# A change to a kernel

A Trainium2 kernel in Tile for eight cores. Each change is traced through the code before it is run; then its result is given, and at the end why.

## The inputs

From the reference program:

~~~python
D_MODEL = 1024
BATCH = 1
SEQ = 256
DEPTH = 2
FOX_HEADS = 8
FOX_HEAD_DIM = 64
FOX_WIDTH = FOX_HEADS * FOX_HEAD_DIM
Q_BLOCK = 128
CONV_CHANNELS = D_MODEL // 2
CONV_WIDTH = 31
MLSTM_HEADS = 8
MLSTM_HEAD_DIM = 128
MLSTM_WIDTH = MLSTM_HEADS * MLSTM_HEAD_DIM
MLSTM_CONV_WIDTH = 4
MLSTM_CHUNK = 64
D_FF = 2816
N_EXPERTS = 8
TOP_K = 2
D_FF_EXPERT = 3584
EPS = 1e-6
IN0_WIDTH = 3 * FOX_WIDTH + FOX_HEADS + 2 * CONV_CHANNELS
IN1_WIDTH = 3 * MLSTM_WIDTH + 2 * MLSTM_HEADS
kernel_name = "fox_conformer_mlstm_moe_hybrid"
_drawn_inputs = setup_float32
def setup_float32(seed: int = 0) -> dict:
    key = jax.random.key(0)
    ks = iter(jax.random.split(key, 32))
    def nrm(shape, scale):
        return jax.random.normal(next(ks), shape, jnp.float32) * scale
    def gain(n):
        return 1.0 + nrm((n,), 0.02)
    D = D_MODEL
    return {
        "x": nrm((BATCH, SEQ, D), 1.0),
        "l0_norm1_g": gain(D),
        "l0_w_in": nrm((D, IN0_WIDTH), D ** -0.5),
        "l0_b_f": 2.0 + nrm((FOX_HEADS,), 0.5),
        "l0_dw_w": nrm((CONV_WIDTH, CONV_CHANNELS), CONV_WIDTH ** -0.5),
        "l0_dw_b": nrm((CONV_CHANNELS,), 0.02),
        "l0_cln_g": gain(CONV_CHANNELS),
        "l0_cln_b": nrm((CONV_CHANNELS,), 0.02),
        "l0_w_out": nrm((FOX_WIDTH + CONV_CHANNELS, D), (FOX_WIDTH + CONV_CHANNELS) ** -0.5),
        "l0_norm2_g": gain(D),
        "l0_w_gate": nrm((D, D_FF), D ** -0.5),
        "l0_w_up": nrm((D, D_FF), D ** -0.5),
        "l0_w_down": nrm((D_FF, D), D_FF ** -0.5),
        "l1_norm1_g": gain(D),
        "l1_w_in": nrm((D, IN1_WIDTH), D ** -0.5),
        "l1_b_i": nrm((MLSTM_HEADS,), 0.1),
        "l1_b_f": 3.0 + nrm((MLSTM_HEADS,), 0.5),
        "l1_conv_w": nrm((MLSTM_CONV_WIDTH, MLSTM_WIDTH), MLSTM_CONV_WIDTH ** -0.5),
        "l1_conv_b": nrm((MLSTM_WIDTH,), 0.02),
        "l1_wq_head": nrm((MLSTM_HEADS, MLSTM_HEAD_DIM, MLSTM_HEAD_DIM), MLSTM_HEAD_DIM ** -0.5),
        "l1_wk_head": nrm((MLSTM_HEADS, MLSTM_HEAD_DIM, MLSTM_HEAD_DIM), MLSTM_HEAD_DIM ** -0.5),
        "l1_hnorm_g": gain(MLSTM_WIDTH),
        "l1_w_out": nrm((MLSTM_WIDTH, D), MLSTM_WIDTH ** -0.5),
        "l1_norm2_g": gain(D),
        "l1_router": nrm((D, N_EXPERTS), D ** -0.5),
        "l1_e_gate": nrm((N_EXPERTS, D, D_FF_EXPERT), D ** -0.5),
        "l1_e_up": nrm((N_EXPERTS, D, D_FF_EXPERT), D ** -0.5),
        "l1_e_down": nrm((N_EXPERTS, D_FF_EXPERT, D), D_FF_EXPERT ** -0.5),
        "final_norm_g": gain(D),
    }
def setup_float32(seed=0):
    import zlib
    import numpy as np
    out = dict(_drawn_inputs(seed))
    spreads = {}
    factors = {'l1_b_i': 64.0,
     'l1_hnorm_g': 2.86,
     'final_norm_g': 7.426,
     'l0_cln_b': 2.674,
     'l1_norm2_g': 6.124}
    for name, (base, spread) in spreads.items():
        noise = np.random.default_rng([zlib.crc32(name.encode()), seed]).standard_normal(out[name].shape)
        drawn = base * np.exp(spread * noise) if base else spread * noise
        out[name] = __import__('jax').numpy.asarray(drawn.astype(out[name].dtype))
    for name, factor in factors.items():
        out[name] = (out[name] * factor).astype(out[name].dtype)
    return out
def setup_inputs():
    return {k: jnp.asarray(v).astype(jnp.bfloat16) for k, v in setup_float32(0).items()}
~~~

## The kernel

This version passes the check below. Parts that the changes do not touch are left out, as marked.

~~~python
import numpy as np
import concourse.bass as bass
import concourse.tile as tile
from concourse import mybir
AF = mybir.ActivationFunctionType
ALU = mybir.AluOpType
AX = mybir.AxisListType
BF, FH, F32, U16 = mybir.dt.bfloat16, mybir.dt.float16, mybir.dt.float32, mybir.dt.uint16
C8 = ("core_a", "core_b", "hbm")
GROUPS = [list(range(8))]
EPS = 1e-6
NEG = -1.0e30
TIERS = (80, 96, 128, 256)
NT = len(TIERS) - 1
def input_shard_spec():
    col, row, vec = (None, C8), (C8, None), (C8,)
    ex = (C8, None, None)
    return {
        "l0_b_f": vec, "l0_dw_w": col, "l0_dw_b": vec, "l0_cln_g": vec, "l0_cln_b": vec,
        "l0_norm2_g": vec, "l1_norm1_g": vec,
        "l0_w_out": col, "l0_w_gate": col, "l0_w_up": col, "l0_w_down": row,
        "l1_b_i": vec, "l1_b_f": vec, "l1_conv_w": col, "l1_conv_b": vec,
        "l1_wq_head": ex, "l1_wk_head": ex, "l1_hnorm_g": vec, "l1_w_out": col,
        "l1_router": row, "l1_e_gate": ex, "l1_e_up": ex, "l1_e_down": ex,
    }
def _consts(nc):
    p = np.arange(128)
    sel4 = np.stack([(p // 16) % 4 == q for q in range(4)])
    return (nc.inline_tensor(np.arange(256, dtype=np.float16)[None], name="iotac"),
            nc.inline_tensor(sel4.astype(np.float16), name="sel4c"),
            nc.inline_tensor(np.eye(8, dtype=np.float32), name="eye8"),
            nc.inline_tensor(((np.arange(16)[:, None] % 2 == 0) == (p[None] >= 64)).astype(np.float32) / 512, name="o512c"))
def kernel(tc, ins, outs):
    nc = tc.nc
    mm = nc.tensor.matmul
    V, S, G = nc.vector, nc.scalar, nc.gpsimd
    SYNC = mybir.DependencyInfo(mybir.DependencyClass.Sync, mybir.DependencyReason.DATA)
    out = outs[0]
    x = ins["x"][0]
    pid = nc.sync.partition_id()
    kiota, ksel4, k8, ko512 = _consts(nc)
    with tc.sbuf_pool(name="sb", bufs=1) as sb, tc.sbuf_pool(name="tmp", bufs=1) as tp, \
            tc.sbuf_pool(name="ew", bufs=7) as ew, tc.psum_pool(name="ps", bufs=4) as pp:
        def T(shape, dt, name, **kw):
            return sb.tile(shape, dt, name=name, **kw)
        def T4(shape, dt, name):
            return sb.tile(shape, dt, name=name, tag="g4k", bufs=5)
        def K1(name):
            return tp.tile([128, 256], F32, name=name, tag="t1k", bufs=8)
        def KH(name):
            return tp.tile([128, 256], FH, name=name, tag="t1h", bufs=6)
        def t_(shape, name, dt=F32):
            return tp.tile(shape, dt, name=name)
        def PS(name, dt=F32, tag="A", bufs=None):
            return pp.tile([128, 512 if dt == F32 else 1024], dt, name=name, tag=tag, bufs=bufs or (4 if tag == "A" else 3))
        def after(i, anchor):
            tc.add_manual_dep(i.ins, anchor.ins.name, SYNC, reason="order")
            return i
        def split(col, name, scale=1.0):
            h = tp.tile([128, 2, col.shape[1]], FH, name=name)
            if scale == 1.0:
                V.tensor_copy(h[:, 0, :], col)
                V.tensor_tensor(h[:, 1, :], col, h[:, 0, :], op=ALU.subtract)
            else:
                V.tensor_scalar(h[:, 0, :], col, scale, None, op0=ALU.mult)
                V.scalar_tensor_tensor(h[:, 1, :], col, scale, h[:, 0, :], op0=ALU.mult, op1=ALU.subtract)
            return h
        def bc(h, part, j):
            return h[:, part, j:j + 1].to_broadcast([128, 128])
        S.preload_act_table_set("natural_log_exp_and_others")
# ... lines 71 to 74 left out
        c16 = T([128, 128], FH, "c16")
        ident = c16[:]
        G.memset(ident, 0.0)
        G.affine_select(out=ident, in_=ident, compare_op=ALU.not_equal, fill=1.0, base=0,
                        pattern=[[-1, 128]], channel_multiplier=1)
# ... lines 80 to 82 left out
        G.affine_select(out=u16, in_=u16, compare_op=ALU.is_ge, fill=0.0, base=0,
                        pattern=[[1, 128]], channel_multiplier=-1)
        zz = T4([128, 512], BF, "zz")
        V.memset(zz[:], 0.0)
        dwr = T([16, 128], BF, "dwr")
        V.memset(dwr[:], 0.0)
        cv = T([128, 14], BF, "cv")
        cf = T([128, 14], F32, "cf")
        V.memset(cv[:], 0.0)
        win0 = ins["l0_w_in"][:, :].rearrange("(k p) c -> p k c", p=128)
        wa = T([128, 8, 4, 64], BF, "wa")
        wv = T([128, 8, 65], BF, "wv")
        for i, off in enumerate((512, 2056, 0, 1544)):
            nc.sync.dma_start(out=wa[:, :, i, :], in_=win0[:, :, bass.ds(pid * 64 + off, 64)])
        nc.sync.dma_start(out=wv[:, :, 0:64], in_=win0[:, :, bass.ds(pid * 64 + 1024, 64)])
        nc.sync.dma_start(out=wv[:, :, 64:65], in_=win0[:, :, bass.ds(pid + 1536, 1)])
        gr = T([16, 128], BF, "gr")
        for i, n in enumerate(("l0_norm1_g", "l1_norm2_g")):
            nc.scalar.dma_start(out=gr[8 * i:8 * i + 8, :], in_=ins[n][:].rearrange("(k p) -> k p", p=128))
        for i in range(2):
            n = 16 - i
            nc.gpsimd.dma_start(out=dwr[0:n, 64 - 64 * i:128 - 64 * i], in_=ins["l0_dw_w"][:, :][i:31:2, :])
        U2 = T([128, 288], FH, "U2")
        G.memset(U2[:], 0.0)
        B0F, DWB, CLG, CLB, BI, BF1, CB1, HNG, G2O, GF, GM = range(11)
        nc.gpsimd.dma_start(out=cv[:, B0F:B0F + 1], in_=ins["l0_b_f"][:].partition_broadcast(128))
        for c, n in ((DWB, "l0_dw_b"), (CLG, "l0_cln_g"), (CLB, "l0_cln_b")):
            for h in range(2):
                nc.gpsimd.dma_start(out=cv[64 * h:64 * h + 64, c:c + 1], in_=ins[n][:].unsqueeze(1))
        cwr = T([4, 128], BF, "cwr")
        iota = T([128, 256], FH, "iota")
        rt = T([128, 8], BF, "rt")
        gf4 = T([4, 256], BF, "gf4")
        sel4 = T([4, 128], FH, "sel4")
        U1 = T([128, 259], FH, "U1")
        G.memset(U1[:, 0:3], 0.0)
        wo0 = T([128, 8, 128], BF, "wo0")
        wg = T([128, 8, 352], BF, "wg")
        wu = T([128, 8, 352], BF, "wu")
        wd = T([128, 3, 1024], BF, "wd")
        w1 = T([128, 8, 386], BF, "w1")
        wif = T([128, 8, 16], BF, "wif")
        wqk = T([128, 2, 128], BF, "wqk")
        wo1 = T([128, 8, 128], BF, "wo1")
        oh = T([128, 8], F32, "oh")
        wor = ins["l0_w_out"][:, :].rearrange("(h r p) c -> h p r c", h=2, p=64)
        win1 = ins["l1_w_in"][:, :].rearrange("(k p) c -> p k c", p=128)
        wgr, wur = (ins[n][:, :].rearrange("(k p) c -> p k c", p=128) for n in ("l0_w_gate", "l0_w_up"))
        bulk = []
        def item(us, dst, src):
            bulk.append((us, dst, src))
        item(0.06, cv[:, GF:GF + 1], ins["l0_norm2_g"][:].unsqueeze(1))
        for h in range(2):
            item(0.73, wo0[64 * h:64 * h + 64, :, :], wor[h])
        smalls = []
        def small(us, dst, src):
            smalls.append((us, dst, src))
        for c, n in ((CB1, "l1_conv_b"), (HNG, "l1_hnorm_g"), (GM, "l1_norm1_g")):
# ... lines 141 to 154 left out
        for m in range(2):
            item(0.8, wd[:, m, :], ins["l0_w_down"][128 * m:128 * m + 128, :])
        item(0.6, wd[0:96, 2, :], ins["l0_w_down"][256:352, :])
        item(1.46, wo1[:], ins["l1_w_out"][:, :].rearrange("(r p) c -> p r c", p=128))
        for i, o in ((1, 0), (0, 130), (2, 258)):
            item(1.46, w1[:, :, o:o + 128], win1[:, :, bass.ds(pid * 128 + 1024 * i, 128)])
        item(0.45, wif[:], win1[:, :, 3072:3088])
        item(0.18, wqk[:, 0, :], ins["l1_wq_head"][0])
        item(0.18, wqk[:, 1, :], ins["l1_wk_head"][0])
        item(0.06, oh[:], k8[bass.ds(pid, 1), :].to_broadcast([128, 8]))
        NCH, FC, NB = 14, 256, 7
        MC = FC // 128
        eg = ins["l1_e_gate"][0].rearrange("(k p) f -> p k f", p=128)
        eu = ins["l1_e_up"][0].rearrange("(k p) f -> p k f", p=128)
        ed = ins["l1_e_down"][0].rearrange("(m p) d -> p m d", p=128)
        chunks = []
        def queue_chunk(c, t=None):
            t = t or [ew.tile([128, 8, FC], BF, name="ewg"), ew.tile([128, 8, FC], BF, name="ewu"),
                 ew.tile([128, MC, 1024], BF, name="ewd")]
            f = slice(c * FC, (c + 1) * FC)
            for d, s in ((t[0], eg[:, :, f]), (t[1], eu[:, :, f])):
                for k in (0, 4):
                    item(0.8, d[:, k:k + 4, :], s[:, k:k + 4, :])
            for m in range(MC):
                item(0.8, t[2][:, m, :], ed[:, c * MC + m, :])
            chunks.append(t)
        for c in range(NB):
            queue_chunk(c)
        def pump(us, anchor=None):
            while bulk and us > 0:
                n, d, s = bulk.pop(0)
                us -= n
                i = nc.sync.dma_start(out=d, in_=s)
                if anchor is not None:
                    after(i, anchor)
        pump(8.0)
        wps = PS("wps", tag="W", bufs=1)
        def warm(n, anchor=None, cols=256):
            for _ in range(n):
                i = mm(wps[:, 0:cols], zz[:, 0:128], zz[:, 0:cols], start=True, stop=True)
                if anchor is not None:
                    after(i, anchor)
        warm(6, cols=512)
        epsc = T([128, 2], F32, "epsc")
        V.memset(epsc[:, 0:1], EPS)
        V.memset(epsc[:, 1:2], 1.0)
        eps, one_c = epsc[:, 0:1], epsc[:, 1:2]
        qs = T([128, 1], F32, "qs")
        V.memset(qs[:], 1.0)
        V.memset(qs[0:64, :], 0.125)
        onesr = T([128, 256], F32, "onesr")
        G.memset(onesr[:], 1.0)
        o512 = T([16, 128], F32, "o512")
        nc.gpsimd.dma_start(out=o512[:], in_=ko512[:, :])
        ysel = T([128, 2], FH, "ysel")
        V.memset(ysel[:], 0.0)
# ... lines 211 to 238 left out
        X3 = bufB[:].bitcast(FH).rearrange("p r (j f) -> p r j f", j=2)
        fin = fint[:]
        shared = [bufA[:], bufB[:], stR[:], st1R[:], st2R[:], fint[:]]
        with tc.collective(replica_groups=GROUPS, shared_outs=shared, sems=11) as cc:
            sems = iter(cc.sems)
            def exchange(dst, src, **kw):
                s = next(sems)
                n = cc.remote_dma_broadcast_einops(dst, src, remote_sem=s, **kw)
                cc.wait_inc(s, n, acquire=[dst])
            def lnexp(dst, ss, n, scale=-0.5):
                S.activation(dst, ss, AF.Ln, bias=eps[0:ss.shape[0]], scale=1.0 / n)
                S.activation(dst, dst, AF.Exp, scale=scale)
# ... lines 251 to 284 left out
            DW = T4([128, 16, 64], FH, "DW")
# ... lines 286 to 315 left out
            y16 = tp.tile([128, 128], FH, name="y16")
            yq = tp.tile([128, 128], BF, name="yq")
            V.tensor_scalar(y16[hi], py[hi, 0:128], cf[hi, DWB:DWB + 1], None, op0=ALU.add)
            V.tensor_scalar(y16[lo], py[hi, 128:256], cf[hi, DWB:DWB + 1], None, op0=ALU.add)
            a_y = S.activation(yq[:], y16[:], AF.Square)
            pst = PS("pst")
            mm(pst[0:2, 0:128], ysel[:], y16[:], start=True, stop=True)
            mm(pst[0:2, 128:256], ysel[:], yq[:], start=True, stop=True)
            st = T([2, 256], F32, "st", tag="row")
            a0 = V.tensor_copy(st[:], pst[0:2, 0:256])
            exchange(stR[:], st[:], repeat="R o f -> S (R o) f")
            pump(5.0, a0)
            pay1 = T([128, 256], FH, "pay1")
            pms = PS("pms", tag="B")
            mm(pms[:, 0:256], o512[:], stR[:], start=True, stop=True)
            HT = lambda n, dt=F32: tp.tile([128, 128], dt, name=n)
            var, dy, yn, sy = HT("var"), HT("dy", FH), HT("yn"), HT("sy")
            S.activation(var[:], pms[:, 0:128], AF.Square)
            V.tensor_tensor(dy[:], y16[:], pms[:, 0:128], op=ALU.subtract)
            V.tensor_tensor(var[:], pms[:, 128:256], var[:], op=ALU.subtract)
            V.tensor_scalar(var[:], var[:], 0.0, None, op0=ALU.max)
            lnexp(var[:], var[:], 1.0)
            V.tensor_tensor(yn[:], dy[:], var[:], op=ALU.mult)
            S.activation(sy[:], yn[:], AF.Exp, bias=cf[:, NLB:NLB + 1], scale=cf[:, NLG:NLG + 1])
            S.activation(sy[:], sy[:], AF.Ln, bias=one_c)
            S.activation(sy[:], sy[:], AF.Exp, scale=-1.0)
# ... lines 342 to 369 left out
            P = T([128, 3, 128], FH, "P")
            PT = T([128, 3, 128], FH, "PT")
# ... lines 372 to 399 left out
            def send_stats(xo, dst, name):
                sq = tp.tile([128, 256], BF, name=name + "q")
                S.activation(sq[:], xo[:], AF.Square)
                pr = PS(name + "p", tag="B")
                mm(pr[0:1, 0:256], ones16[:, 0:1], sq[:], start=True, stop=True)
                row = T([1, 256], F32, name + "w", tag="row")
                a = S.copy(row[:], pr[0:1, 0:256])
                exchange(dst, row[:], repeat="R o f -> S (R o) f")
                return a
            def recv_stats(src, name):
                pr = PS(name + "s", tag="B")
                mm(pr[:, 0:256], o8[:], src, start=True, stop=True)
                r = K1(name + "r")
                lnexp(r[:], pr[:, 0:256], 1024)
                return r
            px1 = PS("px1")
            for r in range(8):
                mm(px1[:, 0:256], wo0[:, r, :], cat[:, r, :], start=r == 0, stop=r == 7)
            pay2 = T([128, 256], FH, "pay2")
            a2 = V.scalar_tensor_tensor(pay2[:], px1[:, 0:256], cf[:, GF:GF + 1], xTg[:], op0=ALU.mult, op1=ALU.add)
            x1o = T([128, 256], F32, "x1o")
            V.tensor_tensor(x1o[:], px1[:, 0:256], xTo[:], op=ALU.add)
            exchange(X1, pay2[:], repeat="R p f -> S p R f")
            warm(14, a2)
            pump(0.8, a2)
            a2 = send_stats(x1o, st1R[:], "n1")
            pump(9.0, a2)
            after(V.tensor_copy(cf[:, BI:GM + 1], cv[:, BI:GM + 1]), a2)
            V.tensor_scalar(cf[:, 11:12], cf[:, CB1:CB1 + 1], -1.0, None, op0=ALU.mult)
            x1g = T([128, 256], F32, "x1g", tag="xTg")
            G.tensor_scalar(x1g[:], x1o[:], cf[:, GM:GM + 1], None, op0=ALU.mult)
            r1 = None
            act = T([128, 3, 256], FH, "act")
            for m in range(3):
                w = 128 if m < 2 else 96
                pg, pu = PS("pg"), PS("pu")
                for k in range(8):
                    mm(pg[0:w, 0:256], wg[:, k, 128 * m:128 * m + w], X1[:, k, :], start=k == 0, stop=k == 7)
                for k in range(8):
                    mm(pu[0:w, 0:256], wu[:, k, 128 * m:128 * m + w], X1[:, k, :], start=k == 0, stop=k == 7)
# ... lines 440 to 478 left out
            Wx = T([128, 8, 144], FH, "Wx")
            after(G.tensor_copy(Wx[:, :, 0:128], wo1[:]), a2)
            pwr3 = pwr[:, 0:64].rearrange("p (r e) -> p r e", r=8)
            V.tensor_copy(Wx[:, :, 128:136], pwr3)
            V.tensor_tensor(Wx[:, :, 136:144], pwr3, Wx[:, :, 128:136], op=ALU.subtract)
            pcw = PS("pcw", tag="B")
            mm(pcw[:, 0:4], cwr[:], ident[0:4, 0:4], start=True, stop=True)
            cwc = T([128, 4], F32, "cwc")
            V.tensor_copy(cwc[:], pcw[:, 0:4])
            pidv = nc.vector.partition_id()
            for i in range(2):
                after(V.tensor_copy(w1[:, :, 128 + i:129 + i], wif[:, :, bass.ds(pidv + 8 * i, 1)]), a3)
            DW1 = T([128, 4, 128], FH, "DW1")
            G.tensor_tensor(DW1[:], ident.unsqueeze(1).to_broadcast([128, 4, 128]),
                            cwc[:].unsqueeze(2).to_broadcast([128, 4, 128]), op=ALU.mult)
            px2 = PS("px2")
            for r in range(8):
                mm(px2[:, 0:256], ident, rv3[:, r, :], start=r == 0, stop=r == 7)
            pay4 = T([128, 256], FH, "pay4")
            a4 = V.scalar_tensor_tensor(pay4[:], px2[:, 0:256], cf[:, GM:GM + 1], x1g[:], op0=ALU.mult, op1=ALU.add)
            x2o = T([128, 256], F32, "x2o")
            V.tensor_tensor(x2o[:], px2[:, 0:256], x1o[:], op=ALU.add)
            exchange(X2, pay4[:], repeat="R p f -> S p R f")
            warm(14, a4)
            pump(0.8, a4)
            a4 = send_stats(x2o, st2R[:], "n2")
            pump(11.0, a4)
            pvi, pu1, po1 = PS("pvi"), PS("pu1"), PS("po1")
            for j in range(2):
                for k in range(8):
                    mm(pvi[:, 130 * j:130 * j + 130], X2[:, k, 128 * j:128 * j + 128], w1[:, k, 0:130], start=k == 0, stop=k == 7)
            for k in range(8):
                mm(pu1[:, 0:256], w1[:, k, 130:258], X2[:, k, :], start=k == 0, stop=k == 7)
# ... lines 512 to 573 left out
            nM = tp.tile([128, 3, 128], F32, name="nM")
# ... lines 575 to 577 left out
            Ew = tp.tile([128, 3, 128], FH, name="Ew")
            S.activation(Ew[:, 0:2, :], nM[:, 0:2, :], AF.Exp, bias=gc[:, 0:1])
            S.activation(Ew[:, 2, :], nM[:, 2, :], AF.Exp, bias=gc[:, 1:2])
            FM = K1("FM")
# ... lines 582 to 591 left out
            x2h = tp.tile([128, 2, 256], FH, name="x2h")
# ... lines 593 to 603 left out
            W = T([128, 3, 128], FH, "W")
# ... lines 605 to 611 left out
            V.tensor_tensor(tt[:], pn[:, 0:256], eo[:], op=ALU.mult)
            den = K1("den")
            S.activation(den[:], pq[:, 0:256], AF.Abs)
            tq = tp.tile([128, 256], BF, name="tq")
            S.activation(tq[:], tt[:], AF.Square)
            V.tensor_tensor(den[:], den[:], FM[:], op=ALU.max)
            V.scalar_tensor_tensor(den[:], den[:], EPS, den[:], op0=ALU.mult, op1=ALU.mult)
            phs = PS("phs", tag="A")
            mm(phs[:, 0:256], ones16, tq[:], start=True, stop=True)
            V.scalar_tensor_tensor(den[:], phs[:, 0:256], 1.0 / 128, den[:], op0=ALU.mult, op1=ALU.add)
            S.activation(den[:], den[:], AF.Ln)
            S.activation(den[:], den[:], AF.Exp, scale=-0.5)
            pay5 = T([128, 256], FH, "pay5")
            a5 = V.scalar_tensor_tensor(pay5[:], tt[:], cf[:, HNG:HNG + 1], den[:], op0=ALU.mult, op1=ALU.mult)
            exchange(HC, pay5[:], repeat="R p f -> S p R f")
            pump(2.0, a5)
            warm(14, a5)
            pay6 = T([128, 2, 146], U16, "pay6")
            p6 = pay6[:, :, 128:146].bitcast(F32)
            xjk = t_([128, 128], "xjk", BF)
            for j in range(2):
                for r in range(8):
                    mm(px3[:, 144 * j:144 * j + 144], HC[:, r, 128 * j:128 * j + 128], Wx[:, r, :], start=False, stop=r == 7 and j == 1)
            for j in range(2):
                S.activation(xjk[:], px3[:, 144 * j:144 * j + 128], AF.Square, accum_out=p6[:, j, 8:9])
            px3v = px3[:, 0:288].rearrange("p (j c) -> p j c", j=2)
            V.tensor_copy(pay6[:, :, 0:128].bitcast(FH), px3v[:, :, 0:128])
            lsh = t_([128, 2, 8], "lsh")
            V.tensor_copy(lsh[:], px3v[:, :, 136:144])
            a6 = V.tensor_tensor(p6[:, :, 0:8], px3v[:, :, 128:136], lsh[:], op=ALU.add)
            exchange(X3r, pay6[:], repeat="R p j f -> S p R j f")
            pump(1000.0, a6)
            warm(26, a6)
            X3l = X3[:, :, :, 128:146].bitcast(F32)
            lg = t_([128, 2, 9], "lg")
            V.tensor_reduce(lg[:], X3l.rearrange("p r j c -> p j c r"), AX.X, ALU.add)
            r3 = t_([128, 2], "r3")
            lnexp(r3[:], lg[:, :, 8], 1024)
            m8 = t_([128, 2, 8], "m8")
            for j in range(2):
                V.max(m8[:, j, :], lg[:, j, 0:8])
            le = t_([128, 2, 8], "le")
            dd = t_([128, 2, 2], "dd")
            lge = t_([128, 2], "lge")
            V.tensor_tensor(le[:], lg[:, :, 0:8], oh[:].unsqueeze(1).to_broadcast([128, 2, 8]), op=ALU.mult)
            V.tensor_reduce(lge[:], le[:], AX.X, ALU.add)
            sl = t_([128, 2], "sl", FH)
            V.tensor_tensor(sl[:], lge[:], m8[:, :, 1], op=ALU.is_ge)
# ... lines 660 to 664 left out
            V.tensor_tensor(dd[:, :, 1], m8[:, :, 1], m8[:, :, 0], op=ALU.subtract)
            V.tensor_tensor(dd[:], dd[:], r3[:].unsqueeze(2).to_broadcast([128, 2, 2]), op=ALU.mult)
            a_e = S.activation(dd[:], dd[:], AF.Exp)
            after(S.preload_act_table_set("silu_and_others"), a_e)
            V.tensor_scalar(dd[:, :, 1], dd[:, :, 1], 1.0, None, op0=ALU.add)
            V.reciprocal(dd[:, :, 1], dd[:, :, 1])
            gt = t_([128, 2], "gt")
            V.tensor_tensor(gt[:], dd[:, :, 0], dd[:, :, 1], op=ALU.mult)
            V.tensor_tensor(gt[:], gt[:], sl[:], op=ALU.mult)
            rsl = t_([128, 2], "rsl_")
            V.tensor_tensor(rsl[:], r3[:], sl[:], op=ALU.mult)
            posb = t_([128, 2], "posb")
            V.tensor_copy(posb[:], pos[:, 0:2])
            X3v = X3[:, :, :, 0:128].rearrange("p (b c) j f -> p b c j f", c=2)
            pres = PS("pres")
            selq = T4([128, 8, 128], FH, "selq")
            G.memset(selq[:], 0.0)
            for q in range(8):
                after(V.tensor_copy(selq[:, q, 16 * q:16 * q + 16], c16[:, bass.ds(pidv * 16, 16)]), a5)
            ET = mybir.EngineType
            tiers_c = T([128, NT], F32, "tiers_c")
            for i in range(NT):
                G.memset(tiers_c[:, i:i + 1], TIERS[i] + 0.5)
            pcnt = PS("pcnt")
            mm(pcnt[:, 0:1], ones16, sl[:, 0:1], start=True, stop=False)
            mm(pcnt[:, 0:1], ones16, sl[:, 1:2], start=False, stop=True)
            tier = T([128, 2], mybir.dt.int32, "tier")
            tmpt = t_([128, 4], "tmpt")
            V.tensor_tensor(tmpt[:, 0:NT], pcnt[:, 0:1].to_broadcast([128, NT]), tiers_c[:], op=ALU.is_gt)
            V.tensor_reduce(tmpt[:, 3:4], tmpt[:, 0:NT], AX.X, ALU.add)
            V.tensor_copy(tier[:, 0:1], tmpt[:, 3:4])
            engs = (ET.PE, ET.Activation, ET.DVE, ET.SP)
# ... lines 697 to 701 left out
            pre = list(chunks)
            def gather(lo, hi_):
                n = hi_ - lo
                for j in range(2):
                    V.tensor_scalar(Pn[:, j, lo:hi_], iota[:, lo:hi_], posb[:, j:j + 1], rsl[:, j:j + 1], op0=ALU.is_equal, op1=ALU.mult)
                for k in range(8):
                    ph = PS("ph")
                    for j in range(2):
                        mm(ph[:, 0:n], X3[:, k, j, 0:128], Pn[:, j, lo:hi_], start=j == 0, stop=j == 1)
                    if k % 2:
                        V.tensor_scalar(hg[:, k, lo:hi_], ph[:, 0:n], g4c[:, k:k + 1], None, op0=ALU.mult)
                    else:
                        S.activation(hg[:, k, lo:hi_], ph[:, 0:n], AF.Copy, scale=g4c[:, k:k + 1])
                for j in range(2):
                    V.tensor_scalar(Pg[:, j, lo:hi_], iota[:, lo:hi_], posb[:, j:j + 1], gt[:, j:j + 1], op0=ALU.is_equal, op1=ALU.mult)
                pgt = PS("pgt", FH)
                for j in range(2):
                    nc.tensor.transpose(pgt[0:n, 128 * j:128 * j + 128], Pg[:, j, lo:hi_], ident)
                V.tensor_copy(PgT[0:n, lo // 128, :], pgt[0:n, 0:256])
            gather(0, 128)
            def moe(C):
                nt = (C + 127) // 128
                chunks[:] = pre
                if nt == 2:
                    gather(128, 256)
                yps = [[PS("yp", tag="B") if t + h < 2 else PS("yp", tag="W", bufs=1) for h in range(2)] for t in range(nt)]
                for c in range(NCH):
                    wgt, wut, wdt = chunks[c]
                    for m in range(MC):
                        pgu = PS("pgu")
                        for wt, o in ((wgt, 0), (wut, 256)):
                            for k in range(8):
                                mm(pgu[:, o:o + C], wt[:, k, 128 * m:128 * m + 128], hg[:, k, 0:C], start=k == 0, stop=k == 7)
                        sgm = tp.tile([128, 256], F32, name="sgm", bufs=2)
                        S.activation(sgm[:, 0:C], pgu[:, 0:C], AF.Silu)
                        av = tp.tile([128, 256], BF, name="av", bufs=3)
                        V.tensor_tensor(av[:, 0:C], sgm[:, 0:C], pgu[:, 256:256 + C], op=ALU.mult)
                        for t in range(nt):
                            n = min(128, C - 128 * t)
                            for h in range(2):
                                mm(yps[t][h][0:n, :], av[:, 128 * t:128 * t + n], wdt[:, m, 512 * h:512 * h + 512],
                                   start=c == 0 and m == 0, stop=c == NCH - 1 and m == MC - 1)
                    if c + NB < NCH:
                        queue_chunk(c + NB, chunks[c])
                        pump(1000.0)
                for t in range(nt):
                    n = min(128, C - 128 * t)
                    for h in range(2):
                        (S.copy if h else V.tensor_copy)(y16_[0:n, t, 512 * h:512 * h + 512], yps[t][h][0:n, :])
                for j in range(2):
                    for h in range(2):
                        pz = PS("pz")
                        for t in range(nt):
                            n = min(128, C - 128 * t)
                            mm(pz[:, :], PgT[0:n, t, 128 * j:128 * j + 128], y16_[0:n, t, 512 * h:512 * h + 512],
                               start=t == 0, stop=t == nt - 1)
                        (S.copy if h else V.tensor_copy)(
                            pay7[:, 4 * j + 2 * h:4 * j + 2 * h + 2, :], pz[:, :].rearrange("p (b f) -> p b f", b=2))
            for i in tc.Switch({e: v for e, v in zip(engs, [tv] * 4)}, len(TIERS)):
                moe(TIERS[i])
            exchange(rv7, pay7[:], rearrange="R (S a) q f -> S (q a) R f")
            for q in range(8):
                j, b = q // 4, q % 4
                mm(pres[:, 0:256], selq[:, q, :], X3v[:, b, :, j, :], start=q == 0, stop=q == 7)
            res = K1("res")
            S.copy(res[:], pres[:, 0:256])
            blk = T([128, 128], F32, "blk")
            i4 = ident.rearrange("p (j b a) -> p j b a", j=2, b=4)
            bt = t_([128, 2, 16], "bt")
            after(V.tensor_reduce(bt[:], i4.rearrange("p j b a -> p j a b"), AX.X, ALU.add), a5)
            V.tensor_copy(blk[:].rearrange("p (j b a) -> p j b a", j=2, b=4),
                          bt[:].unsqueeze(2).to_broadcast([128, 2, 4, 16]))
            pgf = PS("pgf", tag="B")
            mm(pgf[:, 0:256], sel4[:], gf4[:], start=True, stop=True)
            gfb = T([128, 256], F32, "gfb")
            S.copy(gfb[:], pgf[:, 0:256])
            pf = PS("pf")
            for r in range(8):
                mm(pf[:, 0:256], ident, rv7[:, r, :], start=r == 0, stop=r == 7)
            x4 = K1("x4")
            V.tensor_tensor(x4[:], pf[:, 0:256], res[:], op=ALU.add)
            x4q = K1("x4q")
            s4 = t_([128, 1], "s4")
            S.activation(x4q[:], x4[:], AF.Square, accum_out=s4[:])
            p4 = PS("p4", tag="B")
            mm(p4[:, 0:1], blk[:], s4[:], start=True, stop=True)
            r4 = t_([128, 1], "r4")
            lnexp(r4[:], p4[:, 0:1], 1024)
            pay8 = T([128, 256], BF, "pay8")
            V.scalar_tensor_tensor(pay8[:], x4[:], r4[:], gfb[:], op0=ALU.mult, op1=ALU.mult)
            exchange(fin, pay8[:], repeat="R (q a) f -> S (R a) q f", sizes={"q": 8, "a": 16})
        nc.sync.dma_start(out=out[0].rearrange("(j p) d -> p j d", p=128),
                          in_=fin.rearrange("p (j b) f -> p j (b f)", j=2))
~~~

## The check

Each version is built for the chip and then run in the instruction-level simulator with its race detector on. The run must end, and the outputs must be finite and agree with the reference within bounds. A version can fail by a data race, a semaphore race, a deadlock, NaN or inf, wrong values, a read of memory that it has not written, or a refusal by the build. The simulator fills memory that was never written with NaN and refuses most reads of bytes that still belong to an earlier tile. Tile gives a tile its slot at its first write; tiles of one tag take their slots in the order in which the code first writes them, while other ready work may be reordered; a deadlock over slots is found when the kernel is built. The race detector takes semaphore waits and drains, with what follows from them, as order. Queue order serves between TensorE's matmuls and transposes, except in the row-tile case below; on another engine it does not order a compute instruction's write after an earlier compute instruction's read, whatever the distance. It also counts as data races, when nothing orders them, two engines on one PSUM bank and 32-partition quadrant, reads included; two matmuls from different row tiles of one tiling mode into one bank and quadrant; and two Pool instructions in which different Q7 cores both read or both write the same 16 partitions, the cores being counted from each operand's start partition. A wait on an engine's compute instruction covers its earlier compute instructions. Most reads of SBUF or PSUM bytes last written under another tensor's name are refused, padding included.

## Change 1, to the kernel above

~~~diff
--- before.py
+++ after.py
@@ -42,6 +42,7 @@
     with tc.sbuf_pool(name="sb", bufs=1) as sb, tc.sbuf_pool(name="tmp", bufs=1) as tp, \
             tc.sbuf_pool(name="ew", bufs=7) as ew, tc.psum_pool(name="ps", bufs=4) as pp:
         def T(shape, dt, name, **kw):
+            kw.setdefault("bufs", 2 if kw.get("tag") == "pay" else 1)
             return sb.tile(shape, dt, name=name, **kw)
         def T4(shape, dt, name):
             return sb.tile(shape, dt, name=name, tag="g4k", bufs=5)
@@ -90,8 +91,12 @@
         cf = T([128, 14], F32, "cf")
         V.memset(cv[:], 0.0)
         win0 = ins["l0_w_in"][:, :].rearrange("(k p) c -> p k c", p=128)
-        wa = T([128, 8, 4, 64], BF, "wa")
-        wv = T([128, 8, 65], BF, "wv")
+        slotA = sb.tile([128, 6664], BF, name="slotA", tag="slotA")
+        kx = lambda a, n, d: slotA[:, a:a + n].rearrange("p (k c) -> p k c", k=d)
+        wa = slotA[:, 0:2048].rearrange("p (k g c) -> p k g c", k=8, g=4)
+        wv = kx(2048, 520, 8)
+        wo0 = kx(2568, 1024, 8)
+        wd = kx(3592, 3072, 3)
         for i, off in enumerate((512, 2056, 0, 1544)):
             nc.sync.dma_start(out=wa[:, :, i, :], in_=win0[:, :, bass.ds(pid * 64 + off, 64)])
         nc.sync.dma_start(out=wv[:, :, 0:64], in_=win0[:, :, bass.ds(pid * 64 + 1024, 64)])
@@ -116,10 +121,9 @@
         sel4 = T([4, 128], FH, "sel4")
         U1 = T([128, 259], FH, "U1")
         G.memset(U1[:, 0:3], 0.0)
-        wo0 = T([128, 8, 128], BF, "wo0")
-        wg = T([128, 8, 352], BF, "wg")
-        wu = T([128, 8, 352], BF, "wu")
-        wd = T([128, 3, 1024], BF, "wd")
+        slotB = sb.tile([128, 6144], BF, name="slotB", tag="slotB")
+        wg = slotB[:, 0:2816].rearrange("p (k c) -> p k c", k=8)
+        wu = slotB[:, 2816:5632].rearrange("p (k c) -> p k c", k=8)
         w1 = T([128, 8, 386], BF, "w1")
         wif = T([128, 8, 16], BF, "wif")
         wqk = T([128, 2, 128], BF, "wqk")
@@ -162,15 +166,20 @@
         item(0.18, wqk[:, 0, :], ins["l1_wq_head"][0])
         item(0.18, wqk[:, 1, :], ins["l1_wk_head"][0])
         item(0.06, oh[:], k8[bass.ds(pid, 1), :].to_broadcast([128, 8]))
-        NCH, FC, NB = 14, 256, 7
+        NCH, FC, NR, NB = 14, 256, 7, 9
         MC = FC // 128
         eg = ins["l1_e_gate"][0].rearrange("(k p) f -> p k f", p=128)
         eu = ins["l1_e_up"][0].rearrange("(k p) f -> p k f", p=128)
         ed = ins["l1_e_down"][0].rearrange("(m p) d -> p m d", p=128)
         chunks = []
         def queue_chunk(c, t=None):
-            t = t or [ew.tile([128, 8, FC], BF, name="ewg"), ew.tile([128, 8, FC], BF, name="ewu"),
-                 ew.tile([128, MC, 1024], BF, name="ewd")]
+            if t is None and c < NR:
+                t = [ew.tile([128, 8, FC], BF, name="ewg")[:], ew.tile([128, 8, FC], BF, name="ewu")[:],
+                     ew.tile([128, MC, 1024], BF, name="ewd")[:]]
+            elif t is None:
+                n, tag = (6144, "slotB") if c == NR else (6664, "slotA")
+                w = sb.tile([128, n], BF, name="ewx", tag=tag)
+                t = [w[:, 2048 * i:2048 * i + 2048].rearrange("p (k c) -> p k c", k=8 if i < 2 else MC) for i in range(3)]
             f = slice(c * FC, (c + 1) * FC)
             for d, s in ((t[0], eg[:, :, f]), (t[1], eu[:, :, f])):
                 for k in (0, 4):
@@ -195,9 +204,10 @@
                 if anchor is not None:
                     after(i, anchor)
         warm(6, cols=512)
-        epsc = T([128, 2], F32, "epsc")
+        epsc = T([128, 3], F32, "epsc")
         V.memset(epsc[:, 0:1], EPS)
         V.memset(epsc[:, 1:2], 1.0)
+        V.memset(epsc[:, 2:3], -0.5)
         eps, one_c = epsc[:, 0:1], epsc[:, 1:2]
         qs = T([128, 1], F32, "qs")
         V.memset(qs[:], 1.0)
@@ -325,7 +335,7 @@
             a0 = V.tensor_copy(st[:], pst[0:2, 0:256])
             exchange(stR[:], st[:], repeat="R o f -> S (R o) f")
             pump(5.0, a0)
-            pay1 = T([128, 256], FH, "pay1")
+            pay1 = T([128, 256], FH, "pay1", tag="pay")
             pms = PS("pms", tag="B")
             mm(pms[:, 0:256], o512[:], stR[:], start=True, stop=True)
             HT = lambda n, dt=F32: tp.tile([128, 128], dt, name=n)
@@ -415,7 +425,7 @@
             px1 = PS("px1")
             for r in range(8):
                 mm(px1[:, 0:256], wo0[:, r, :], cat[:, r, :], start=r == 0, stop=r == 7)
-            pay2 = T([128, 256], FH, "pay2")
+            pay2 = T([128, 256], FH, "pay2", tag="pay")
             a2 = V.scalar_tensor_tensor(pay2[:], px1[:, 0:256], cf[:, GF:GF + 1], xTg[:], op0=ALU.mult, op1=ALU.add)
             x1o = T([128, 256], F32, "x1o")
             V.tensor_tensor(x1o[:], px1[:, 0:256], xTo[:], op=ALU.add)
@@ -423,7 +433,7 @@
             warm(14, a2)
             pump(0.8, a2)
             a2 = send_stats(x1o, st1R[:], "n1")
-            pump(9.0, a2)
+            pump(9.6, a2)
             after(V.tensor_copy(cf[:, BI:GM + 1], cv[:, BI:GM + 1]), a2)
             V.tensor_scalar(cf[:, 11:12], cf[:, CB1:CB1 + 1], -1.0, None, op0=ALU.mult)
             x1g = T([128, 256], F32, "x1g", tag="xTg")
@@ -486,6 +496,7 @@
             cwc = T([128, 4], F32, "cwc")
             V.tensor_copy(cwc[:], pcw[:, 0:4])
             pidv = nc.vector.partition_id()
+            pidg = nc.gpsimd.partition_id()
             for i in range(2):
                 after(V.tensor_copy(w1[:, :, 128 + i:129 + i], wif[:, :, bass.ds(pidv + 8 * i, 1)]), a3)
             DW1 = T([128, 4, 128], FH, "DW1")
@@ -494,7 +505,7 @@
             px2 = PS("px2")
             for r in range(8):
                 mm(px2[:, 0:256], ident, rv3[:, r, :], start=r == 0, stop=r == 7)
-            pay4 = T([128, 256], FH, "pay4")
+            pay4 = T([128, 256], FH, "pay4", tag="pay")
             a4 = V.scalar_tensor_tensor(pay4[:], px2[:, 0:256], cf[:, GM:GM + 1], x1g[:], op0=ALU.mult, op1=ALU.add)
             x2o = T([128, 256], F32, "x2o")
             V.tensor_tensor(x2o[:], px2[:, 0:256], x1o[:], op=ALU.add)
@@ -502,7 +513,7 @@
             warm(14, a4)
             pump(0.8, a4)
             a4 = send_stats(x2o, st2R[:], "n2")
-            pump(11.0, a4)
+            pump(13.6, a4)
             pvi, pu1, po1 = PS("pvi"), PS("pu1"), PS("po1")
             for j in range(2):
                 for k in range(8):
@@ -621,11 +632,21 @@
             V.scalar_tensor_tensor(den[:], phs[:, 0:256], 1.0 / 128, den[:], op0=ALU.mult, op1=ALU.add)
             S.activation(den[:], den[:], AF.Ln)
             S.activation(den[:], den[:], AF.Exp, scale=-0.5)
-            pay5 = T([128, 256], FH, "pay5")
+            pay5 = T([128, 256], FH, "pay5", tag="pay")
             a5 = V.scalar_tensor_tensor(pay5[:], tt[:], cf[:, HNG:HNG + 1], den[:], op0=ALU.mult, op1=ALU.mult)
             exchange(HC, pay5[:], repeat="R p f -> S p R f")
-            pump(2.0, a5)
+            pump(4.0, a5)
             warm(14, a5)
+            pgf = PS("pgf")
+            after(mm(pgf[:, 0:256], sel4[:], gf4[:], start=True, stop=True), a5)
+            gfb = T([128, 256], F32, "gfb")
+            S.activation(gfb[:], pgf[:, 0:256], AF.Copy, scale=32.0)
+            blk = T([128, 128], F32, "blk")
+            bt = t_([128, 2, 16], "bt")
+            i4 = ident.rearrange("p (j b a) -> p j b a", j=2, b=4)
+            after(V.tensor_reduce(bt[:], i4.rearrange("p j b a -> p j a b"), AX.X, ALU.add), a5)
+            V.tensor_copy(blk[:].rearrange("p (j b a) -> p j b a", j=2, b=4),
+                          bt[:].unsqueeze(2).to_broadcast([128, 2, 4, 16]))
             pay6 = T([128, 2, 146], U16, "pay6")
             p6 = pay6[:, :, 128:146].bitcast(F32)
             xjk = t_([128, 128], "xjk", BF)
@@ -642,6 +663,15 @@
             exchange(X3r, pay6[:], repeat="R p j f -> S p R j f")
             pump(1000.0, a6)
             warm(26, a6)
+            selq = T4([128, 8, 128], FH, "selq")
+            G.memset(selq[:], 0.0)
+            for q in range(8):
+                after(G.tensor_copy(selq[:, q, 16 * q:16 * q + 16], c16[:, bass.ds(pidg * 16, 16)]), a5)
+            X3v = X3[:, :, :, 0:128].rearrange("p (b c) j f -> p b c j f", c=2)
+            pres = PS("pres", tag="W", bufs=1)
+            for q in range(8):
+                j, b = q // 4, q % 4
+                mm(pres[:, 0:256], selq[:, q, :], X3v[:, b, :, j, :], start=q == 0, stop=False)
             X3l = X3[:, :, :, 128:146].bitcast(F32)
             lg = t_([128, 2, 9], "lg")
             V.tensor_reduce(lg[:], X3l.rearrange("p r j c -> p j c r"), AX.X, ALU.add)
@@ -675,12 +705,6 @@
             V.tensor_tensor(rsl[:], r3[:], sl[:], op=ALU.mult)
             posb = t_([128, 2], "posb")
             V.tensor_copy(posb[:], pos[:, 0:2])
-            X3v = X3[:, :, :, 0:128].rearrange("p (b c) j f -> p b c j f", c=2)
-            pres = PS("pres")
-            selq = T4([128, 8, 128], FH, "selq")
-            G.memset(selq[:], 0.0)
-            for q in range(8):
-                after(V.tensor_copy(selq[:, q, 16 * q:16 * q + 16], c16[:, bass.ds(pidv * 16, 16)]), a5)
             ET = mybir.EngineType
             tiers_c = T([128, NT], F32, "tiers_c")
             for i in range(NT):
@@ -724,71 +748,66 @@
                 chunks[:] = pre
                 if nt == 2:
                     gather(128, 256)
-                yps = [[PS("yp", tag="B") if t + h < 2 else PS("yp", tag="W", bufs=1) for h in range(2)] for t in range(nt)]
-                for c in range(NCH):
-                    wgt, wut, wdt = chunks[c]
-                    for m in range(MC):
-                        pgu = PS("pgu")
-                        for wt, o in ((wgt, 0), (wut, 256)):
-                            for k in range(8):
-                                mm(pgu[:, o:o + C], wt[:, k, 128 * m:128 * m + 128], hg[:, k, 0:C], start=k == 0, stop=k == 7)
-                        sgm = tp.tile([128, 256], F32, name="sgm", bufs=2)
-                        S.activation(sgm[:, 0:C], pgu[:, 0:C], AF.Silu)
-                        av = tp.tile([128, 256], BF, name="av", bufs=3)
-                        V.tensor_tensor(av[:, 0:C], sgm[:, 0:C], pgu[:, 256:256 + C], op=ALU.mult)
-                        for t in range(nt):
-                            n = min(128, C - 128 * t)
-                            for h in range(2):
-                                mm(yps[t][h][0:n, :], av[:, 128 * t:128 * t + n], wdt[:, m, 512 * h:512 * h + 512],
-                                   start=c == 0 and m == 0, stop=c == NCH - 1 and m == MC - 1)
-                    if c + NB < NCH:
+                CP = 128 * nt
+                nb = 512 // CP
+                ybs = [PS("yp", tag="B" if i < 3 else "A") for i in range(8 // nb)]
+                yv = [y[:, :].rearrange("p (b c) -> p b c", c=CP) for y in ybs]
+                avs = []
+                def down(s):
+                    c, m = divmod(s, MC)
+                    for b in range(8):
+                        mm(yv[b // nb][:, b % nb, 0:C], chunks[c][2][:, m, 128 * b:128 * b + 128], avs[s][:, 0:C],
+                           start=s == 0 and b % nb == 0, stop=s == NCH * MC - 1 and b % nb == nb - 1)
+                    if m == MC - 1 and c + NB < NCH:
                         queue_chunk(c + NB, chunks[c])
                         pump(1000.0)
+                for s in range(NCH * MC):
+                    c, m = divmod(s, MC)
+                    pgu = PS("pgu")
+                    for w, o in ((0, 0), (1, 256)):
+                        for k in range(8):
+                            mm(pgu[:, o:o + C], chunks[c][w][:, k, 128 * m:128 * m + 128], hg[:, k, 0:C], start=k == 0, stop=k == 7)
+                    sgm = tp.tile([128, 256], F32, name="sgm", bufs=2)
+                    S.activation(sgm[:, 0:C], pgu[:, 0:C], AF.Silu)
+                    avs.append(tp.tile([128, 256], BF, name="av", bufs=4))
+                    V.tensor_tensor(avs[s][:, 0:C], sgm[:, 0:C], pgu[:, 256:256 + C], op=ALU.mult)
+                    if s > 1:
+                        down(s - 2)
+                down(NCH * MC - 2)
+                down(NCH * MC - 1)
+                for i, y in enumerate(yv):
+                    (S.copy if i % 2 else V.tensor_copy)(pay7[:, nb * i:nb * i + nb, 0:C], y[:, :, 0:C])
                 for t in range(nt):
                     n = min(128, C - 128 * t)
                     for h in range(2):
-                        (S.copy if h else V.tensor_copy)(y16_[0:n, t, 512 * h:512 * h + 512], yps[t][h][0:n, :])
-                for j in range(2):
-                    for h in range(2):
+                        pyt = PS("pyt", FH)
+                        for b in range(4):
+                            nc.tensor.transpose(pyt[0:n, 128 * b:128 * b + 128], pay7[:, 4 * h + b, 128 * t:128 * t + n], ident)
+                        (S.copy if h else V.tensor_copy)(y16_[0:n, t, 512 * h:512 * h + 512], pyt[0:n, 0:512])
+                for h in range(2):
+                    for j in range(2):
                         pz = PS("pz")
                         for t in range(nt):
                             n = min(128, C - 128 * t)
                             mm(pz[:, :], PgT[0:n, t, 128 * j:128 * j + 128], y16_[0:n, t, 512 * h:512 * h + 512],
                                start=t == 0, stop=t == nt - 1)
-                        (S.copy if h else V.tensor_copy)(
+                        (S.copy if j else V.tensor_copy)(
                             pay7[:, 4 * j + 2 * h:4 * j + 2 * h + 2, :], pz[:, :].rearrange("p (b f) -> p b f", b=2))
             for i in tc.Switch({e: v for e, v in zip(engs, [tv] * 4)}, len(TIERS)):
                 moe(TIERS[i])
             exchange(rv7, pay7[:], rearrange="R (S a) q f -> S (q a) R f")
-            for q in range(8):
-                j, b = q // 4, q % 4
-                mm(pres[:, 0:256], selq[:, q, :], X3v[:, b, :, j, :], start=q == 0, stop=q == 7)
-            res = K1("res")
-            S.copy(res[:], pres[:, 0:256])
-            blk = T([128, 128], F32, "blk")
-            i4 = ident.rearrange("p (j b a) -> p j b a", j=2, b=4)
-            bt = t_([128, 2, 16], "bt")
-            after(V.tensor_reduce(bt[:], i4.rearrange("p j b a -> p j a b"), AX.X, ALU.add), a5)
-            V.tensor_copy(blk[:].rearrange("p (j b a) -> p j b a", j=2, b=4),
-                          bt[:].unsqueeze(2).to_broadcast([128, 2, 4, 16]))
-            pgf = PS("pgf", tag="B")
-            mm(pgf[:, 0:256], sel4[:], gf4[:], start=True, stop=True)
-            gfb = T([128, 256], F32, "gfb")
-            S.copy(gfb[:], pgf[:, 0:256])
-            pf = PS("pf")
             for r in range(8):
-                mm(pf[:, 0:256], ident, rv7[:, r, :], start=r == 0, stop=r == 7)
-            x4 = K1("x4")
-            V.tensor_tensor(x4[:], pf[:, 0:256], res[:], op=ALU.add)
+                mm(pres[:, 0:256], ident, rv7[:, r, :], start=False, stop=r == 7)
             x4q = K1("x4q")
             s4 = t_([128, 1], "s4")
-            S.activation(x4q[:], x4[:], AF.Square, accum_out=s4[:])
+            S.activation(x4q[:], pres[:, 0:256], AF.Square, accum_out=s4[:])
             p4 = PS("p4", tag="B")
             mm(p4[:, 0:1], blk[:], s4[:], start=True, stop=True)
             r4 = t_([128, 1], "r4")
-            lnexp(r4[:], p4[:, 0:1], 1024)
+            V.tensor_scalar(r4[:], p4[:, 0:1], 1024 * EPS, None, op0=ALU.add)
+            G.tensor_tensor(r4[:], r4[:], epsc[:, 2:3], op=ALU.pow)
             pay8 = T([128, 256], BF, "pay8")
-            V.scalar_tensor_tensor(pay8[:], x4[:], r4[:], gfb[:], op0=ALU.mult, op1=ALU.mult)
+            V.scalar_tensor_tensor(pay8[:], pres[:, 0:256], r4[:], gfb[:], op0=ALU.mult, op1=ALU.mult)
             exchange(fin, pay8[:], repeat="R (q a) f -> S (R a) q f", sizes={"q": 8, "a": 16})
         nc.sync.dma_start(out=out[0].rearrange("(j p) d -> p j d", p=128),
                           in_=fin.rearrange("p (j b) f -> p j (b f)", j=2))
~~~

### Trace

1. Inventory, in the diff's order.
- `T` gets a default `bufs`: 2 for tag `pay`, else 1.
- `wa`, `wv`, `wo0`, `wd` become views of `slotA` (6664 bf16); `wg`, `wu` become views of `slotB` (6144).
- `NB` goes from 7 to 9. Chunks 7 and 8 are `ewx` tiles on the tags of `slotB` and `slotA`.
- `epsc` gains a column of -0.5.
- `pay1`, `pay2`, `pay4`, `pay5` share tag `pay`. Pump amounts grow.
- `pgf`, `gfb` (times 32), `bt`, `blk` move up to a5.
- `selq` copies move to Pool with `pidg`. `pres` moves to bank tag W and opens before the Switch.
- `moe` computes its down product transposed, lagging by two steps, and adds the `pyt` transposes.
- The tail accumulates rv7 onto `pres` and uses `ALU.pow` on Pool.

2. Slot layout. The views of `slotA` end at 2048, 2568, 3592 and 6664, which agrees with 8*4*64, 8*65, 8*128 and 3*1024. `slotB` uses 2816 + 2816 = 5632 of 6144. The printed subscripts of `wa`, `wv`, `wo0` and `wd` have the old ranks, so they fit. `ewx` uses three pieces of 2048: two as [8,256], one as [2,1024]. All 6144 elements are written by the six items of `queue_chunk`, so no matmul meets old bytes.

3. Could a DMA into `ewx` wait for ever? It needs every accessor of the earlier slot tile to be done. The bulk list puts `wd`, `wo1`, `w1`, `wif`, `wqk`, `oh` and chunks 0 to 6 before chunk 7. Printed items other than chunks sum to about 10.4, without the left-out `wg` and `wu` items; chunks 0 to 6 add 7 * 4.8 = 33.6, so chunk 7 begins beyond 44. Printed pumps through `pump(9.6, a2)` sum to 8 + 5 + 0.8 + 9.6 = 23.4, and through `pump(13.6, a4)` to 37.8. Some pumps may lie in left-out lines. The sync-loaded weights that the layer-0 feed-forward needs precede the chunks in the list, so a chunk DMA held on the queue does not hold back its own releaser. No cycle appears in the printed lines.

4. Space in bytes per partition. Removed weights: 4096 + 1040 + 2048 + 6144 + 5632 + 5632 = 24592. Slots: 13328 + 12288 = 25616, so +1024. Four `pay` tiles of 512 become two slots, so -1024. `av` grows by one buffer, +512; `epsc` by 4. The growth is small; the full total cannot be formed.

5. Tag `pay`: does `pay4` overwrite `pay1` while its broadcast is reading? The slot is given at the first write of `pay4` after the release of `pay1`, which depends on all accessors, and `exchange` passes the tile as source. By the time of `pay4` two further exchanges have been consumed through `cc.wait_inc`. This closes.

6. `pgf` takes an A bank after a5. Its operands `sel4` [4,128] and `gf4` [4,256] are loaded by left-out lines, and Tile tracks those writes. Its bank serves only it, so no second row tile meets it there. `gfb` is read out by ScalarE at scale 32.

7. `selq` on Pool: `G.memset`, then eight `G.tensor_copy` from `c16` at `bass.ds(pidg * 16, 16)`. Every operand is SBUF and starts at partition 0, so each Q7 core keeps its own 16 partitions, and Tile orders the memset before the copies. The column offset is dynamic on the free axis, as with `pidv`. The `zz` readers, `warm(26, a6)`, come before the memset in the code in both versions.

8. `pres` in W. `wps` holds the only W slot until `warm(26, a6)`, the last printed warm. `pres` is written after it, and `moe` no longer takes W. Banks: A 4, B 3, W 1, eight in all. `pres` opens with start at q=0 and stays open across the Switch; no other matmul is given that bank. The Trainium skill states that a `first_mm` clears only its own bank and written quadrants, so starts in other banks leave the bits set and `start=False` for r=0 adds. The sum is res + moe, as before.

9. `moe`, C=80: CP=128, nb=4, two `yp` banks in B. At s=0, b=0 starts bank 0; b=1 to 3 write columns 128b to 128b+80 with clear bits and so overwrite; b=4 starts bank 1. At s=1 all add. Only one matmul in each bank clears bits, the first issued there, which is the idiom that the skill's PSUM page permits for disjoint columns. Middle trip s=14: gate and up of c=7 (`slotB`), then down(12), c=6. End: down(26), down(27), with stop.

10. C=256: CP=256, nb=2, four banks: three B and one A. The A `yp` is first written in down(0), after the `pgu` tiles of s=0, 1 and 2; each of these `pgu` is released by its Silu and multiply, which need nothing from down. Three A banks stay for `pgu`. `gather(128, 256)` finishes with A first. No slot cycle.

11. Refill. down at odd s with c=0 to 4 calls `queue_chunk(c + 9, chunks[c])`; appends land at indices 9 to 13. Gate and up of chunk c were read at steps 2c and 2c+1, before this call, and the down reads just precede it, so the DMA follows all readers. Chunk 9 is first read at s=18, after its queueing at s=3. `avs` has 4 buffers and a lag of two.

12. Orientation: lhsT `wdt` [f, 128 d], rhs `av` [f, C] gives [d, tokens]. Copies fill `pay7[:, b, 0:C]`. Transposes read exactly 0:C, giving `pyt[0:n, 128b:]`, and the result goes to `y16_` at 512h + 128b. Unwritten columns beyond C are not read. `pz` then rewrites all of `pay7` with dependencies on the transposes. Does `pyt` in FH match `pay7`? The definition of `pay7` is left out; its exchange feeds a matmul with the fp16 `ident`, and nothing printed contradicts fp16. PSUM reads alternate VectorE and ScalarE on different banks.

13. Tail. r4 = (ss + 1024·EPS)^-0.5 and `gfb` carries 32 = sqrt(1024), so the product equals the old rsqrt(ss/1024 + EPS) times gain. VectorE moves `p4` from PSUM to `r4`; the Pool op has SBUF operands only. Whether Pool takes `ALU.pow` the Trainium skill does not say; no printed line speaks against it. The final `scalar_tensor_tensor` has one PSUM tensor, `pres`, and waits for `r4`, hence follows the ScalarE Square on that bank. The removed `res` and `x4` carried only waits that the direct reads of `pres` now have. Exchange count stays within the 11 semaphores.

14. Weighing. No race, unwritten read or arithmetic error is found. The riskiest new access is the refilling of `slotA` and `slotB` by chunks 8 and 7; it closes on the bulk order and on Tile's release of the earlier tile. Residual doubts are the pow on Pool and the left-out dtype of `pay7`. The forecast is that the version passes.

Verdict before the run: it passes the check (chance of passing: 77 in 100).

### Result

The version passed the check.

## Why change 1 passed

A near version deadlocked:

~~~text
concourse.bass_interp.DeadlockException: Deadlock detected!
Tile pgu_1180 (needed by I-1177, BassTileSwitchBlock from kernel.py::795) is waiting for a slot of tag 'A' of pool 'ps' (bufs=4); only 1 of that tag's slots is held (by pres_1064), but this control-flow block can't start until as many are free as its body uses.
If the tiles on a line above must be live at the same time, raise bufs= for their tag or give some of them another tag.
Core 0, ins I-4713, InstRemoteDMABroadcastHostgenTriggerAnt from kernel.py::255 deadlocked waiting for instruction I-2892, InstTensorCopy from kernel.py::778 to complete in instruction I-4713
[cut]
~~~

From that version to this one (the hunks that bear on the fault; 6 others are left out):

~~~diff
--- before.py
+++ after.py
@@ -668,5 +669,5 @@
                 after(G.tensor_copy(selq[:, q, 16 * q:16 * q + 16], c16[:, bass.ds(pidg * 16, 16)]), a5)
             X3v = X3[:, :, :, 0:128].rearrange("p (b c) j f -> p b c j f", c=2)
-            pres = PS("pres")
+            pres = PS("pres", tag="W", bufs=1)
             for q in range(8):
                 j, b = q // 4, q % 4
@@ -750,5 +751,5 @@
                 CP = 128 * nt
                 nb = 512 // CP
-                ybs = [PS("yp", tag="B") if i < 3 else PS("yp", tag="W", bufs=1) for i in range(8 // nb)]
+                ybs = [PS("yp", tag="B" if i < 3 else "A") for i in range(8 // nb)]
                 yv = [y[:, :].rearrange("p (b c) -> p b c", c=CP) for y in ybs]
                 avs = []
~~~

The place most easily broken is PSUM slot supply at the Switch. `pres` is opened before it and read after it, so it holds a bank throughout. The near version had `pres = PS("pres")` on tag A, while its four-bank arm took three B banks and W for `yp`. Its message says a `pgu` tile of tag A waits, that only one A slot is held, by `pres_1064`, and that the block cannot start until as many are free as its body uses. The rule, from the message, for a tag none of whose slots is held at entry by a tile that the body uses: as many of the tag's slots as the block's body uses must be free at entry. With one of four A slots held for the block's whole length, a body using four can never start; the broadcast behind it then waits on a copy, likely the one into `pay7`.

Here `pres = PS("pres", tag="W", bufs=1)` takes the bank that `wps` leaves after `warm(26, a6)`, and `tag="B" if i < 3 else "A"` keeps `yp` off W. All four A slots can be free at entry. Inside the widest arm one A bank goes to `yp` and three serve `pgu`; `down(s - 2)` needs nothing that a later `pgu` holds back. The bits of `pres` survive the arms because no other tile has its bank.

On a chip. No chip run of this version is shown, and a pass in the simulator leaves that open.

The trace in hindsight. The forecast was right. Steps 8 and 10 decided it: `pres` in W with `moe` off W, and three A banks left for `pgu`. Neither stated the entry rule, which only the near version's message shows.

Step 5 counts short with "two further exchanges". The printed lines show two sends between `pay1` and `pay4`, that of `pay2` into `X1` and that of the statistics of `x1o` into `st1R`; `rv3`, which `px2` sums for `pay4`, implies a third in left-out lines. The closing reason remains Tile's release.

The pass settles the pow on Pool, the fp16 transposes of `pay7` and the total space in the simulator. Steps 3, 4 and 12 rested on left-out lines.

To carry over. When a PSUM tile is opened before a Switch, not used in it and read after it, and no tile that the body uses holds a slot of its tag at entry, check that its tag still leaves as many free slots at entry as the whole block's body uses of that tag.
